# A change to a kernel

A Trainium2 kernel in raw Bass. Each change is traced through the code before it is run; then its result is given, and at the end why.

## The inputs

From the reference program:

~~~python
D_MODEL = 1024
BATCH = 1
SEQ = 512
DEPTH = 2
DEC_BATCH = 8
DEC_SEQ = 16
PAST_LEN = 128
CHUNK = 64
N_EVEN = (DEPTH + 1) // 2
N_ODD = DEPTH // 2
N_HEADS = 8
N_KV_HEADS = 2
Q_PER_KV = N_HEADS // N_KV_HEADS
HEAD_DIM = 64
ATTN_WIDTH = N_HEADS * HEAD_DIM
KV_WIDTH = N_KV_HEADS * HEAD_DIM
WINDOW = 128
WINDOW_CHUNKS = WINDOW // CHUNK
N_BUCKETS = 32
MAX_DISTANCE = 128
CONV_WIDTH = D_MODEL // 2
CONV_K = 3
IN_WIDTH = ATTN_WIDTH + 2 * KV_WIDTH + 3 * CONV_WIDTH
MIX_WIDTH = ATTN_WIDTH + CONV_WIDTH
SPLIT_POINTS = (ATTN_WIDTH, ATTN_WIDTH + KV_WIDTH, ATTN_WIDTH + 2 * KV_WIDTH,
                ATTN_WIDTH + 2 * KV_WIDTH + CONV_WIDTH, ATTN_WIDTH + 2 * KV_WIDTH + 2 * CONV_WIDTH)
POOL_SIZES = (2, 4, 8, 16)
POOL_GROUPS = len(POOL_SIZES)
POOL_GROUP = D_MODEL // POOL_GROUPS
POOL_MAX = max(POOL_SIZES)
D_FF = 2816
EPS = 1e-6
NEG = -1e30
kernel_name = "hybrid_streaming_encoder_step"
_drawn_inputs = setup_inputs
def setup_inputs(seed: int = 0) -> dict:
    key = jax.random.key(seed)
    ks = jax.random.split(key, 20)
    f32 = jnp.float32
    def nrm(k, shape, s):
        return s * jax.random.normal(k, shape, f32)
    lc = min(WINDOW, PAST_LEN)
    return {
        "x_prompt": nrm(ks[0], (BATCH, SEQ, D_MODEL), 1.0),
        "x_sample": nrm(ks[1], (DEC_BATCH, DEC_SEQ, D_MODEL), 1.0),
        "cache_attn_k": nrm(ks[2], (N_EVEN, DEC_BATCH, lc, N_KV_HEADS, HEAD_DIM), 1.0),
        "cache_attn_v": nrm(ks[3], (N_EVEN, DEC_BATCH, lc, N_KV_HEADS, HEAD_DIM), 1.0),
        "cache_conv": nrm(ks[4], (N_EVEN, DEC_BATCH, CONV_K - 1, CONV_WIDTH), 1.0),
        "cache_pool": nrm(ks[5], (N_ODD, DEC_BATCH, POOL_MAX - 1, D_MODEL), 1.0),
        "norm_g": 1.0 + nrm(ks[6], (DEPTH, 3, D_MODEL), 0.05),
        "ffn_w_gate": nrm(ks[7], (DEPTH, 2, D_MODEL, D_FF), D_MODEL ** -0.5),
        "ffn_w_up": nrm(ks[8], (DEPTH, 2, D_MODEL, D_FF), D_MODEL ** -0.5),
        "ffn_w_down": nrm(ks[9], (DEPTH, 2, D_FF, D_MODEL), D_FF ** -0.5),
        "mix_w_in": nrm(ks[10], (N_EVEN, D_MODEL, IN_WIDTH), D_MODEL ** -0.5),
        "mix_w_out": nrm(ks[11], (N_EVEN, MIX_WIDTH, D_MODEL), MIX_WIDTH ** -0.5),
        "conv_w": nrm(ks[12], (N_EVEN, CONV_K, CONV_WIDTH), CONV_K ** -0.5),
        "attn_sinks": nrm(ks[13], (N_EVEN, N_HEADS), 0.5),
        "rel_bias_table": nrm(ks[14], (N_BUCKETS, N_HEADS), 0.5),
        "pool_w": nrm(ks[15], (N_ODD, POOL_GROUPS, POOL_GROUP, POOL_GROUP), POOL_GROUP ** -0.5),
        "pool_scale": 1.0 + nrm(ks[16], (N_ODD, D_MODEL), 0.1),
        "final_norm_g": 1.0 + nrm(ks[17], (D_MODEL,), 0.05),
    }
def setup_inputs(seed=0):
    import zlib
    import numpy as np
    out = dict(_drawn_inputs(seed))
    spreads = {}
    factors = {'attn_sinks': 35.656, 'rel_bias_table': 2.917}
    for name, (base, spread) in spreads.items():
        noise = np.random.default_rng([zlib.crc32(name.encode()), seed]).standard_normal(out[name].shape)
        drawn = base * np.exp(spread * noise) if base else spread * noise
        out[name] = __import__('jax').numpy.asarray(drawn.astype(out[name].dtype))
    for name, factor in factors.items():
        out[name] = (out[name] * factor).astype(out[name].dtype)
    return out
~~~

## The kernel

This version passes the check below. Parts that the changes do not touch are left out, as marked.

~~~python
from contextlib import ExitStack
import numpy as np
import concourse.bass as bass
from concourse import mybir
F32 = mybir.dt.float32
F32R = mybir.dt.float32r
ACT = mybir.ActivationFunctionType
ALU = mybir.AluOpType
AX = mybir.AxisListType
P = 128
D_MODEL, D_FF = 1024, 2816
SEQ, STREAMS, T_NEW = 512, 8, 16
TOKENS = SEQ + STREAMS * T_NEW
# ... lines 14 to 20 stand in the diff
EPS = 1e-6
# ... lines 22 to 27 stand in the diff
IN_CHUNK = {"ffn0": 0, "mix": 22, "ffn1": 31, "ffn2": 53, "pool": 75, "ffn3": 76}
IN_CHUNKS = 98
IN_UNIT = {"ffn0": 0, "mix": 44, "ffn1": 62, "ffn2": 106, "ffn3": 150}
OUT_UNIT = {"ffn0": 0, "mix": 48, "ffn1": 64, "ffn2": 112, "pool": 160, "ffn3": 176}
OUT_CHUNK = {"ffn0": 0, "mix": 24, "ffn1": 32, "ffn2": 56, "ffn3": 80}
# ... lines 33 to 38 stand in the diff
PAIRED = [(a, h) for i in range(4) for h in (0, 1) for a in (2 * i, 2 * i + 1)]
HALVES = [(a, h) for h in (0, 1) for a in range(8)]
MIX_UNITS = [(0, 0), (0, 1)] + [(2 * i + 1 + a, h) for i in range(4) for h in (0, 1) for a in (0, 1)]
ATTN_UNITS = NCHUNK + STREAMS // 2
# ... lines 43 to 48 stand in the diff
def steps(eng, n, body, peel_first=False, peel_last=False):
    lo, hi = int(peel_first), n - int(peel_last)
    if peel_first:
        body(0)
    if hi - lo == 1:
        body(lo)
    elif hi > lo:
        with eng.Fori(lo, hi) as i:
            body(i)
    if peel_last:
        body(n - 1)
def bucket_one_hot():
    out = np.zeros((NBUCKETS, LINE), np.float32)
    for i in range(LINE - 1):
# ... lines 63 to 66 left out
        else:
            b = 8
            while b < 15 and n * n >= 64 * 2 ** (b - 7):
# ... lines 70 to 84 stand in the diff
        def sbuf(name, shape, dt=F32):
            return keep(nc.sbuf_tensor(name, shape, dt))
        def over(name, shape, at, dt=F32):
            return nc.alloc_sbuf_tensor_at(name, shape, dt, offset=at)
        base = -(-nc.sbuf_base // 32) * 32
        a_hi = sbuf("a_hi", [P, 8, TOKENS], F32R)
        a_lo = sbuf("a_lo", [P, 8, TOKENS], F32R)
        out_hi = sbuf("out_hi", [P, 2, 8, P], F32R)
        out_lo = sbuf("out_lo", [P, 2, 8, P], F32R)
        A_HI, A_LO = base, base + 8 * TOKENS * 4
# ... lines 95 to 98 left out
        in_hi = sbuf("in_hi", [P, 2, 2, 8, P], F32R)
# ... lines 100 to 102 left out
        ss = sbuf("ss", [P, 2, HALF])
        rstd = sbuf("rstd", [P, 2, HALF])
        t1 = sbuf("t1", [P, 2, HALF])
        t2 = sbuf("t2", [P, 2, HALF])
        mean_w = sbuf("mean_w", [P, P])
        ident = sbuf("ident", [P, P])
        eps = sbuf("eps", [P, 8])
# ... lines 110 to 115 stand in the diff
        vs_nat = over("vs_nat", [T_NEW, STREAMS, P], arena + 4096)
        ck_t = over("ck_t", [P, STREAMS, P], arena + 8192)
# ... lines 118 to 132 left out
        kv_rows = over("kv_rows", [P, 3, P], A_HI + 18080)
        ck_nat = over("ck_nat", [P, STREAMS, P], A_LO + 12800)
        cconv_nat = over("cconv_nat", [16, CONV_T * P], A_LO + 16896)
        x_nat = over("x_nat", [P, 5, D_MODEL], A_HI)
        vec_nat = over("vec_nat", [V_ROWS, P], A_LO)
        y_nat = over("y_nat", [P, 5, D_MODEL], A_HI)
# ... lines 139 to 155 stand in the diff
        in_landed = [sem(f"in_landed{i}") for i in range(2)]
        out_landed = [sem(f"out_landed{i}") for i in range(2)]
        start_landed = [sem(f"x_landed{i}") for i in range(5)]
        vec_landed, const_landed, line_stored, bias_landed = sem("vec_landed"), sem("const_landed"), sem("line_stored"), sem("bias_landed")
        cache_landed, pool_landed = sem("cache_landed"), sem("pool_landed")
        stored = sem("stored")
        in_hi_done, in_split = sem("in_hi_done"), sem("in_split")
        out_hi_done, out_split = sem("out_hi_done"), sem("out_split")
        in_mm, in_read = sem("in_mm"), sem("in_read")
        gate_scaled, silu_done, hidden_done, hidden_hi, hidden_lo = (
            sem("gate_scaled"), sem("silu_done"), sem("hidden_done"), sem("hidden_hi"), sem("hidden_lo"))
        out_mm, x_updated = sem("out_mm"), sem("x_updated")
        sq_done, ss_done, xg_hi_done, xg_lo_done = sem("sq_done"), sem("ss_done"), sem("xg_hi_done"), sem("xg_lo_done")
        rms_done = sem("rms_done")
        mean_mm, rstd_done, ss_cleared = sem("mean_mm"), sem("rstd_done"), sem("ss_cleared")
        pool_ready, dve_ready = sem("pool_ready"), sem("dve_ready")
# ... lines 172 to 178 stand in the diff
        cache_copied = sem("cache_copied")
        u_cleared, tap0_done, conv_done = sem("u_cleared"), sem("tap0_done"), sem("conv_done")
        branch_done, branch_hi, branch_lo = sem("branch_done"), sem("branch_hi"), sem("branch_lo")
        tail_turned, tail_copied = sem("tail_turned"), sem("tail_copied")
        scores_mm, scores_biased, max_done, exp_done = sem("scores_mm"), sem("scores_biased"), sem("max_done"), sem("exp_done")
# ... lines 184 to 196 stand in the diff
            return t1[:, i]
        def attn_views(t, a):
            if t < NCHUNK:
                dst = a[:, 0:4, t * CHUNK:(t + 1) * CHUNK].rearrange("p (a g) q -> p a g q", a=2)
                src = psum[:, 4:6, 384:512].rearrange("p a (g q) -> p a g q", g=2)
            else:
                s = 2 * (t - NCHUNK)
                dst = a[:, 0:4, SEQ + s * T_NEW:SEQ + (s + 2) * T_NEW].rearrange("p j (s t) -> p s j t", s=2)
                src = psum[:, 4:6, 384:448].rearrange("p s (j t) -> p s j t", j=4)
            return dst, src
        def conv_views(j, half, tap):
            if half == 0:
# ... lines 209 to 216 stand in the diff
            def in_free(n):
                wait(sp, in_split, 2 * n - 2)
# ... lines 219 to 258 left out
            def load_pool():
                n = IN_CHUNK["pool"]
                in_free(n)
                for t in range(2):
                    src = pool_w[0, 2 * t:2 * t + 2].rearrange("g (k p) c -> p (g k) c", p=P)
                    dst = in_raw[:, n % 2, t].rearrange("p (q m) c -> p q (m c)", m=2)
                    sp.dma_start(dst, src).then_inc(in_landed[n % 2], 16)
# ... lines 266 to 272 stand in the diff
                    steps(sp, 3, lambda i: load_ffn_out(phase, layer, which, g, 2 + 2 * i))
                    if g < 2:
# ... lines 275 to 299 left out
            load_ffn("ffn1", 0, 1, start_ffn_in("ffn2", 1, 0), start_ffn_out("ffn2", 1, 0))
            load_ffn("ffn2", 1, 0, pool_then_ffn3, start_ffn_out("ffn3", 1, 1))
# ... lines 302 to 315 stand in the diff
                pe.matmul(dst, w_hi, v_hi, start=first, stop=False)
                pe.matmul(dst, w_hi, v_lo, start=False, stop=False)
                return pe.matmul(dst, w_lo, v_hi, start=False, stop=last)
# ... lines 319 to 324 stand in the diff
                for t in range(2):
                    if t and between:
# ... lines 327 to 331 left out
            def xg_ready(m, half):
                wait(pe, xg_lo_done, 16 * SPLIT_NORM[m] + (16 if half else first_half_count(m)))
            def out_unit(phase, c, d, group_k, v, half, ready):
# ... lines 335 to 341 left out
                last.then_inc(out_mm, 1)
            def ffn(phase, index):
                m = NORM[phase]
                for g, gk in enumerate(GROUPS):
                    f0 = sum(GROUPS[:g])
                    def in_body(i, peeled):
                        n = IN_CHUNK[phase] + f0 + 2 * i
                        u = IN_UNIT[phase] + 2 * f0 + 4 * i
                        for q, (j, half) in enumerate(((0, 0), (1, 0), (0, 1), (1, 1))):
# ... lines 351 to 356 stand in the diff
                        with pe.Fori(1, gk // 2) as i:
# ... lines 358 to 360 left out
                    hidden = 44 * index + 2 * (f0 + gk)
                    def out_body(i):
# ... lines 363 to 370 stand in the diff
            for half in range(2):
                for s, (tile, lo, hi) in enumerate(((0, 0, 128), (1, 0, 128), (2, 0, 64)) if half == 0 else ((2, 64, 128), (3, 0, 128), (4, 0, 128))):
                    pe.wait_ge(start_landed[tile], 16)
                for d in range(KT):
                    i = half * 8 + d
                    wait(pe, x_ready, i - 3)
                    at = 0
# ... lines 378 to 493 left out
            for p, (d, half) in enumerate(PAIRED):
                if p in (0, 2):
                    pe.wait_ge(branch_lo, 6 + 2 * half)
                    pe.wait_ge(attn_lo, ATTN_UNITS)
# ... lines 498 to 546 stand in the diff
                for t in range(2):
                    act.activation(in_hi[:, slot, t], in_raw[:, slot, t], ACT.Copy).then_inc(in_hi_done, 1)
            def out_hi_split(d, landed, k, used):
                wait(act, out_landed[d % 2], landed)
                wait(act, out_mm, used)
                act.activation(out_hi[:, d % 2, 0:k], out_raw[:, d % 2, 0:k], ACT.Copy).then_inc(out_hi_done, 1)
            def toward_norm(m, p, d, half, v):
                if v is not None:
                    act.wait_ge(x_updated, v + 1)
                wait(act, ss_done, 16 * m + p - 1)
                act.activation(sq(p % 2), x[:, d, cols(half)], ACT.Square).then_inc(sq_done, 1)
                if m in SPLIT_NORM:
                    act.activation(xg_hi[:, d, cols(half)], x[:, d, cols(half)], ACT.Copy,
                                   scale=vec[:, bass.ds(8 * m + d, 1)]).then_inc(xg_hi_done, 1)
            def ffn(phase, index):
                after = AFTER[phase]
                for g, gk in enumerate(GROUPS):
# ... lines 564 to 583 left out
                    elif end:
                        steps(act, gk // 2 - 1, in_body)
                        in_body(gk // 2 - 1, False)
# ... lines 587 to 595 stand in the diff
                                j = q - 2
                                if isinstance(i, int) and i == 3 and g == 2:
# ... lines 598 to 608 stand in the diff
                if tile == 0:
# ... lines 610 to 614 left out
            act.activation(vec[:, :], psum[:, 7, 0:V_ROWS], ACT.Copy).then_inc(vec_ready, 1)
            act.wait_ge(vec_ready, 1)
            def start_tile(i):
                half, d = i // 8, i % 8
                act.wait_ge(x_turned, i + 1)
                act.activation(x[:, d, cols(half)], psum[:, i % 4, 0:HALF], ACT.Copy).then_inc(x_ready, 1)
# ... lines 621 to 624 left out
            in_hi_split(0, 0, 0, False)
# ... lines 626 to 633 stand in the diff
            ffn("ffn0", 0)
# ... lines 635 to 719 left out
            act.activation(conv_rows[:, :], psum[0:18, 7, :], ACT.Copy).then_inc(tail_copied, 1)
            for p, (d, half) in enumerate(PAIRED):
                toward_norm(NORM["ffn1"], p, d, half, OUT_UNIT["mix"] + p)
                if half:
                    if d < 6:
# ... lines 725 to 762 stand in the diff
                for t in range(2):
                    wait(dve, in_hi_done, split + t + 1)
                    dve.tensor_tensor(in_lo[:, slot, t], in_raw[:, slot, t], in_hi[:, slot, t].bitcast(F32), ALU.subtract).then_inc(in_split, 1)
            def out_lo_split(slot, c, k):
                wait(dve, out_hi_done, c + 1)
                dve.tensor_tensor(out_lo[:, slot, 0:k], out_raw[:, slot, 0:k], out_hi[:, slot, 0:k].bitcast(F32), ALU.subtract).then_inc(out_split, 1)
            def toward_norm(m, p, d, half):
                wait(dve, sq_done, 16 * m + p + 1)
# ... lines 771 to 776 stand in the diff
                    dve.scalar_tensor_tensor(xg_lo[:, d, cols(half)], x[:, d, cols(half)], vec[:, bass.ds(8 * m + d, 1)],
                                             xg_hi[:, d, cols(half)].bitcast(F32), ALU.mult, ALU.subtract).then_inc(xg_lo_done, 1)
            def update_x(v, d, half, bank, scale):
                wait(dve, out_mm, v + 1)
# ... lines 781 to 790 stand in the diff
                for g, gk in enumerate(GROUPS):
# ... lines 792 to 818 left out
                    elif phase == "ffn3" and g == 2:
                        steps(dve, gk // 2 - 1, in_body)
# ... lines 821 to 842 stand in the diff
            dve.memset(ss[:, 1], 0.0).then_inc(ss_cleared, 1)
            dve.memset(stats[:], 0.0).then_inc(dve_ready, 1)
            dve.wait_ge(vec_ready, 1)
            for i in range(16):
                toward_norm(0, i, i % 8, i // 8)
# ... lines 848 to 855 stand in the diff
            def bias_scores(t):
# ... lines 857 to 978 left out
            for p, (d, half) in enumerate(PAIRED):
# ... lines 980 to 1050 stand in the diff
            pool.wait_ge(ident_cleared, 1)
            pool.affine_select(out=ident[:], in_=ident[:], compare_op=ALU.not_equal, fill=1.0, base=0,
# ... lines 1053 to 1079 left out
            for t in range(ATTN_UNITS):
                n = min(t + 1, 3) * CHUNK if t < NCHUNK else PAST + T_NEW
                pool.wait_ge(inv_done, t + 1)
                for q in range(4 if t < NCHUNK else 2):
                    rows = probs[:, q // 2, q % 2, 1:1 + n]
                    last = pool.tensor_scalar(rows, rows, stats[:, 2, q:q + 1], None, ALU.mult)
                last.then_inc(probs_done, 1)
# ... lines 1087 to 1128 stand in the diff
OUTPUTS = [(1, SEQ, D_MODEL), (STREAMS, T_NEW, D_MODEL), (1, 1, WINDOW, 2, HD), (1, 1, WINDOW, 2, HD), (1, 1, 2, 512),
# ... lines 1130 to 1140 left out
    for i, shape in enumerate(OUTPUTS):
# ... lines 1142 to 1145 left out
~~~

## The check

Each version is built for the chip and then run in the instruction-level simulator with its race detector on. The run must end, and the outputs must be finite and agree with the reference within bounds. A version can fail by a data race, a semaphore race, a deadlock, NaN or inf, wrong values, a read of memory that it has not written, or a refusal by the build. The simulator fills memory that was never written with NaN and refuses most reads of bytes that still belong to an earlier tile. The race detector takes semaphore waits and drains, with what follows from them, as order. Queue order serves between TensorE's matmuls and transposes, except in the row-tile case below; on another engine it does not order a compute instruction's write after an earlier compute instruction's read, whatever the distance. It also counts as data races, when nothing orders them, two engines on one PSUM bank and 32-partition quadrant, reads included; two matmuls from different row tiles of one tiling mode into one bank and quadrant; and two Pool instructions in which different Q7 cores both read or both write the same 16 partitions, the cores being counted from each operand's start partition. A wait on an engine's compute instruction covers its earlier compute instructions. Most reads of SBUF or PSUM bytes last written under another tensor's name are refused, padding included.

## Change 1, to the kernel above

~~~diff
--- before.py
+++ after.py
@@ -14,7 +14,7 @@
 HALF = TOKENS // 2
 KT = D_MODEL // P
 FT = D_FF // P
-GROUPS = (8, 8, 6)
+GROUPS = (6, 8, 8)
 CHUNK, WINDOW, HD = 64, 128, 64
 NCHUNK = SEQ // CHUNK
 PAST = 128
@@ -22,6 +22,7 @@
 SCALE = HD ** -0.5
 POOL_SIZES = (2, 4, 8, 16)
 HIST = 15
+BAND = 4 * P + 16
 NBUCKETS = 32
 LINE = 256
 CONV_T = 4
@@ -33,6 +34,7 @@
 OUT_LANDED = {"ffn0": (0, 16), "mix": (192, 48), "ffn1": (384, 16), "ffn2": (576, 16), "ffn3": (768, 16)}
 NORM = {"ffn0": 0, "mix": 1, "ffn1": 2, "ffn2": 3, "pool": 4, "ffn3": 5, "end": 6}
 SPLIT_NORM = {0: 0, 1: 1, 2: 2, 3: 3, 5: 4}
+ROWS_NORM = {4: 0, 6: 1}
 AFTER = {"ffn0": "mix", "mix": "ffn1", "ffn1": "ffn2", "ffn2": "pool", "pool": "ffn3", "ffn3": "end"}
 V_SCALE, V_CONV, V_ROWS = 56, 64, 76
 MIX_CHUNKS = [("kv", 0), ("q", 0), ("q", 1), ("conv", 0), ("conv", 1), ("conv", 2), ("conv", 3), ("gate", 0), ("gate", 1)]
@@ -43,6 +45,8 @@
 ATTN_FROM = 4
 def first_half_count(m):
     return 8 if m in (0, 5) else 14
+def first_k(phase):
+    return 8 if phase == "mix" else GROUPS[0]
 def wait(eng, sem, value):
     if not isinstance(value, int) or value > 0:
         eng.wait_ge(sem, value)
@@ -70,15 +74,23 @@
                 b += 1
         out[b + (16 if rel > 0 else 0), i] = 1.0
     return out
-def inverse_counts():
-    t = np.arange(16)
-    return np.stack([1.0 / np.minimum(t + 1, w) for w in POOL_SIZES]).astype(np.float32)
+def pooling_bands():
+    out = np.zeros((P, len(POOL_SIZES), BAND), np.float32)
+    r, c = np.arange(P)[:, None], np.arange(P)[None, :]
+    for i, w in enumerate(POOL_SIZES):
+        near = (c - r >= 0) & (c - r < w)
+        out[:, i, 0:P] = near / w - (r == c)
+        out[:, i, P:2 * P] = near / np.minimum(c + 1, w) - (r == c)
+        out[:, i, 2 * P:3 * P] = (near & (r // T_NEW == c // T_NEW)) / w - (r == c)
+        out[:, i, 3 * P:4 * P] = ((r // HIST == c // T_NEW) & (c % T_NEW - (r % HIST - HIST) < w)) / w
+        out[:, i, 4 * P:4 * P + 15] = (P + c[:, :15] - r < w) / w
+    return out
 def build(nc, ins, outs):
     (x_prompt, x_sample, cache_k, cache_v, cache_conv, cache_pool, norm_g, w_gate, w_up, w_down, w_in, w_out,
      conv_w, sinks, bias_table, pool_w, pool_scale, final_g) = ins
     (y_prompt, y_sample, new_k_p, new_v_p, new_conv_p, new_pool_p, new_k_s, new_v_s, new_conv_s, new_pool_s) = outs
     one_hot_dram = nc.inline_tensor(bucket_one_hot(), name="bucket_one_hot").ap()
-    inv_count_dram = nc.inline_tensor(inverse_counts(), name="inverse_counts").ap()
+    bands_dram = nc.inline_tensor(pooling_bands(), name="pooling_bands").ap()
     line_dram = nc.dram_tensor("bias_lines", (8, CHUNK, LINE), F32, kind="Internal").ap()
     with ExitStack() as stack:
         keep = stack.enter_context
@@ -110,6 +122,7 @@
         vec = sbuf("vec", [P, V_ROWS])
         sink_p = sbuf("sink_p", [P, 2, 2, 1])
         sink_s = sbuf("sink_s", [P, 1])
+        row_rstd = sbuf("row_rstd", [P, 8])
         stats = sbuf("stats", [P, 3, 4])
         arena = -(-nc.sbuf_base // 32) * 32
         v_nat = over("v_nat", [P, NCHUNK, P], arena)
@@ -139,17 +152,11 @@
         one_hot = over("one_hot", [NBUCKETS, LINE], A_LO + 512)
         table = over("table", [NBUCKETS, 8], A_LO + 1536)
         line = over("line", [8, LINE], A_LO + 1568)
-        hp_p = over("hp_p", [P, KT, HIST + SEQ], arena)
-        hp_s = over("hp_s", [P, KT, STREAMS, HIST + T_NEW], arena + 16864)
+        h_rows = over("h_rows", [P, 5, D_MODEL], arena)
+        h_hist = over("h_hist", [STREAMS * HIST, D_MODEL], arena + 20480)
         XG_HI, XG_LO = OUT_HI + 16384 + 20480, OUT_HI + 16384 + 2 * 20480
-        cpool_nat = over("cpool_nat", [STREAMS * HIST, D_MODEL], XG_HI)
-        inv_count = over("inv_count", [P, 4, 16], XG_LO)
-        fresh = over("fresh", [P, 2, 16], XG_LO + 256)
-        diff = over("diff", [P, 2, 2, HALF], XG_LO + 384)
-        win = over("win", [P, 2, 2, HALF + HIST], XG_LO + 5504)
-        win_s = over("win_s", [P, 2, 2, STREAMS, HIST + T_NEW], XG_LO + 10880)
-        pool_rows = over("pool_rows", [STREAMS * HIST, 2, D_MODEL], XG_HI + 4096)
-        h_tail = over("h_tail", [P, KT, STREAMS * HIST], XG_HI + 12288)
+        bands = over("bands", [P, len(POOL_SIZES), BAND], XG_HI)
+        xg = over("xg", [P, KT, TOKENS], XG_LO)
         psum = keep(nc.psum_tensor("psum", [P, 8, 512], F32))
         def sem(name):
             return keep(nc.semaphore(name))
@@ -172,7 +179,6 @@
         vec_turned, vec_ready = sem("vec_turned"), sem("vec_ready")
         x_turned, x_ready = sem("x_turned"), sem("x_ready")
         line_mm, line_ready = sem("line_mm"), sem("line_ready")
-        y_ready, y_turned, y_copied = sem("y_ready"), sem("y_turned"), sem("y_copied")
         u_done, tap1_done, tail_kept = sem("u_done"), sem("tap1_done"), sem("tail_kept")
         kv_turned, kv_copied = sem("kv_turned"), sem("kv_copied")
         vs_turned, ck_turned, cconv_turned = sem("vs_turned"), sem("ck_turned"), sem("cconv_turned")
@@ -184,13 +190,10 @@
         max_found, ident_cleared = sem("max_found"), sem("ident_cleared")
         inv_done, probs_done, probs_turned, probs_copied = sem("inv_done"), sem("probs_done"), sem("probs_turned"), sem("probs_copied")
         values_mm, attn_hi, attn_lo = sem("values_mm"), sem("attn_hi"), sem("attn_lo")
-        h_tail_ready = sem("h_tail_ready")
-        h_ready, pool_hist, pool_hist_mm, pool_step = sem("h_ready"), sem("pool_hist"), sem("pool_hist_mm"), sem("pool_step")
-        win_done, win_s_done, diff_s_done = sem("win_done"), sem("win_s_done"), sem("diff_s_done")
-        diff_done, diff_hi, diff_lo = sem("diff_done"), sem("diff_hi"), sem("diff_lo")
+        band_mm, band_hi, band_lo = sem("band_mm"), sem("band_hi"), sem("band_lo")
+        xg_done, row_sums_mm, row_rms_done, row_rstd_done = sem("xg_done"), sem("row_sums_mm"), sem("row_rms_done"), sem("row_rstd_done")
+        rows_turned, rows_left, rows_right = sem("rows_turned"), sem("rows_left"), sem("rows_right")
         kv_stored, conv_stored, rows_stored = sem("kv_stored"), sem("conv_stored"), sem("rows_stored")
-        y_copied_b = sem("y_copied_b")
-        rows_turned, rows_copied = sem("rows_turned"), sem("rows_copied")
         def cols(half, lo=0, hi=HALF):
             return slice(half * HALF + lo, half * HALF + hi)
         def sq(i):
@@ -209,8 +212,6 @@
                 return [(conv_y[:, j, 0:HALF], u_p[:, j % 2, tap:tap + HALF])]
             return [(conv_y[:, j, HALF:SEQ], u_p[:, j % 2, HALF + tap:SEQ + tap]),
                     (conv_y[:, j, SEQ:].rearrange("p (s t) -> p s t", s=STREAMS), u_s[:, j % 2, :, tap:tap + T_NEW])]
-        def g_level(level):
-            return {1: 0, 2: 1, 4: 0, 8: 1, 16: 0}[level]
         block = keep(nc.Block())
         @block.sync
         def _(sp):
@@ -266,7 +267,7 @@
             def load_ffn(phase, layer, which, next_in, next_out):
                 for g in range(3):
                     f0 = sum(GROUPS[:g]) + 2
-                    n_in = 4 if g < 2 else 2
+                    n_in = GROUPS[g] // 2 - (g == 2)
                     steps(sp, n_in, lambda i: load_ffn_in(phase, layer, which, f0 + 2 * i))
                     if g == 2:
                         next_in()
@@ -302,14 +303,14 @@
             load_one_in("ffn3", 1, 1, 1)
             load_ffn("ffn3", 1, 1, lambda: None, lambda: None)
             for tile in range(5):
-                sp.wait_ge(y_copied, tile + 1)
-                sp.wait_ge(y_copied_b, tile + 1)
+                sp.wait_ge(rows_left, 5 + tile + 1)
+                sp.wait_ge(rows_right, 5 + tile + 1)
                 dst = y_prompt[0, tile * P:(tile + 1) * P] if tile < 4 else y_sample.rearrange("s t d -> (s t) d")
                 sp.dma_start(dst, y_nat[:, tile]).then_inc(stored, 16)
             sp.wait_ge(stored, 16 * 5)
             sp.wait_ge(conv_stored, 16 * 2)
             sp.wait_ge(kv_stored, 16 * 4)
-            sp.wait_ge(rows_stored, 16 * 2)
+            sp.wait_ge(rows_stored, 16 * 9)
         @block.tensor
         def _(pe):
             def product(dst, w_hi, w_lo, v_hi, v_lo, first, last):
@@ -319,6 +320,21 @@
             def norm_mean(m, half):
                 wait(pe, ss_done, 16 * m + (16 if half else first_half_count(m)))
                 pe.matmul(psum[:, 6 + half, 0:HALF], mean_w[:], ss[:, half], start=True, stop=True).then_inc(mean_mm, 1)
+            def row_sums(r, tiles):
+                m = NORM[("pool", "end")[r]]
+                wait(pe, ss_done, 16 * m + (14 if tiles[0] == 0 else 16))
+                for tile in tiles:
+                    last = pe.matmul(psum[:, 6, tile:tile + 1], ss[:].rearrange("p a t -> p (a t)")[:, tile * P:(tile + 1) * P],
+                                     mean_w[:, 0:1], start=True, stop=True)
+                last.then_inc(row_sums_mm, 1)
+            def turn_rows(r, tile):
+                wait(pe, xg_done, 16 * r + (14 if tile < 2 else 16))
+                wait(pe, rows_left, 5 * r + tile - 1)
+                wait(pe, rows_right, 5 * r + tile - 1)
+                for d in range(KT):
+                    last = pe.transpose(psum[:, 2 * (tile % 2) + d // 4, (d % 4) * P:(d % 4 + 1) * P],
+                                        xg[:, d, tile * P:(tile + 1) * P], ident[:, :])
+                last.then_inc(rows_turned, 1)
             def in_unit(phase, n, slot, j, u, half, between=None):
                 wait(pe, in_split, 2 * n + 2)
                 wait(pe, in_read, u - 1)
@@ -351,6 +367,8 @@
                             if peeled and g == 0 and j == 0:
                                 xg_ready(m, half)
                                 norm_mean(m, half)
+                            if peeled and index == 3 and q == 1:
+                                pe.wait_ge(x_updated, OUT_UNIT["ffn3"])
                             in_unit(phase, n + j, (IN_CHUNK[phase] + j) % 2, q % 2, u + q, half)
                     if g == 0:
                         in_body(0, True)
@@ -363,8 +381,13 @@
                         c = OUT_CHUNK[phase] + 8 * g + 2 * i
                         v = OUT_UNIT[phase] + 16 * g + 4 * i
                         for q, (j, half) in enumerate(((0, 0), (1, 0), (0, 1), (1, 1))):
+                            if rows is not None and isinstance(i, int) and i == 3 and q == 3:
+                                row_sums(rows, (0, 1))
+                                turn_rows(rows, 0)
+                                turn_rows(rows, 1)
                             out_unit(phase, c + j, j, gk, v + q, half, (hidden_lo, hidden - 2 + 2 * half) if j == 0 else None)
-                    steps(pe, 4, out_body, peel_first=(index == 0 and g == 0))
+                    rows = ROWS_NORM.get(NORM[AFTER[phase]]) if g == 2 else None
+                    steps(pe, 4, out_body, peel_first=(index == 0 and g == 0), peel_last=rows is not None)
             pe.wait_ge(pool_ready, 1)
             pe.wait_ge(vec_landed, 16 * 4)
             pe.transpose(psum[:, 7, 0:V_ROWS], vec_nat[:, :], ident[0:V_ROWS, 0:V_ROWS]).then_inc(vec_turned, 1)
@@ -498,49 +521,59 @@
                 out_unit("mix", OUT_CHUNK["mix"] + d, d, 8, OUT_UNIT["mix"] + p, half, None)
             ffn("ffn1", 1)
             ffn("ffn2", 2)
-            m = NORM["pool"]
-            norm_mean(m, 0)
-            norm_mean(m, 1)
+            row_sums(0, (2, 3, 4))
+            for tile in (2, 3, 4):
+                turn_rows(0, tile)
             pe.wait_ge(pool_landed, 16 * 2)
-            for d in range(KT):
-                last = pe.transpose(psum[:, d // 4, (d % 4) * P:(d % 4) * P + STREAMS * HIST],
-                                    cpool_nat[:, d * P:(d + 1) * P], ident[0:STREAMS * HIST, 0:STREAMS * HIST])
-            last.then_inc(pool_hist_mm, 1)
-            pe.wait_ge(pool_hist, 2)
-            pe.wait_ge(h_tail_ready, 1)
-            for d in range(KT):
-                pe.transpose(psum[0:HIST, d // 4, (d % 4) * P:(d % 4 + 1) * P], hp_p[:, d, SEQ:SEQ + HIST], ident[:, :])
-                last = pe.transpose(psum[0:STREAMS * HIST, 2 + d // 4, (d % 4) * P:(d % 4 + 1) * P], h_tail[:, d, :], ident[:, :])
-            last.then_inc(rows_turned, 1)
+            pe.wait_ge(rows_left, 5)
+            pe.wait_ge(rows_right, 5)
+            pe.wait_ge(x_updated, OUT_UNIT["pool"])
+            for i in range(2 * KT):
+                g, half, d = i // 4, i // 2 % 2, 2 * (i // 4) + i % 2
+                wait(pe, band_lo, i - 3)
+                dst = psum[:, 4 + (i + 2) % 4]
+                c = slice(d * P, d * P + P)
+                own, first, new, old = (bands[:, g, k * P:(k + 1) * P] for k in range(4))
+                spill = bands[:, g, 4 * P:4 * P + 15]
+                if half == 0:
+                    parts = [(0, first, 0), (1, own, 128), (2, own[:, 0:64], 256), (0, spill, 128), (1, spill, 256)]
+                else:
+                    parts = [(2, own[:, 64:128], 0), (3, own, 64), (4, new, 192), (2, spill, 64)]
+                for q, (tile, band, at) in enumerate(parts):
+                    last = pe.matmul(dst[:, at:at + band.shape[1]], h_rows[:, tile, c], band, start=(q == 0), stop=(half == 0 and q == 4))
+                if half:
+                    last = pe.matmul(dst[:, 192:320], h_hist[:, c], old[0:STREAMS * HIST], start=False, stop=True)
+                last.then_inc(band_mm, 1)
             n = IN_CHUNK["pool"]
             pe.wait_ge(in_split, 2 * n + 2)
             for p, (d, half) in enumerate(HALVES):
                 v = OUT_UNIT["pool"] + p
                 wait(pe, x_updated, v - 1)
-                pe.wait_ge(diff_lo, 4 * half + d // 2 + 1)
+                pe.wait_ge(band_lo, min(4 * (d // 2) + 2 * half + 2, 16))
                 for k in range(2):
                     block_at = ((d // 2) * 2 + k) * 2 + d % 2
-                    last = product(psum[:, 4 + p % 2, 0:HALF], in_hi[:, n % 2, block_at // 8, block_at % 8],
+                    last = product(psum[:, 2 + p % 2, 0:HALF], in_hi[:, n % 2, block_at // 8, block_at % 8],
                                    in_lo[:, n % 2, block_at // 8, block_at % 8],
                                    a_hi[:, (d // 2) * 2 + k, cols(half)], a_lo[:, (d // 2) * 2 + k, cols(half)], k == 0, k == 1)
                 last.then_inc(out_mm, 1)
             ffn("ffn3", 3)
-            m = NORM["end"]
-            norm_mean(m, 0)
-            norm_mean(m, 1)
-            for tile in range(5):
-                pe.wait_ge(y_ready, 8 if tile < 2 else 16)
-                wait(pe, y_copied, tile - 1)
-                wait(pe, y_copied_b, tile - 1)
-                for d in range(KT):
-                    last = pe.transpose(psum[:, 2 * (tile % 2) + d // 4, (d % 4) * P:(d % 4 + 1) * P],
-                                        x[:, d, tile * P:(tile + 1) * P], ident[:, :])
-                last.then_inc(y_turned, 1)
+            row_sums(1, (2, 3, 4))
+            for tile in (2, 3, 4):
+                turn_rows(1, tile)
         @block.scalar
         def _(act):
             def rms(m, half):
-                act.wait_ge(mean_mm, 2 * m + half + 1)
+                act.wait_ge(mean_mm, 2 * SPLIT_NORM[m] + half + 1)
                 act.activation(rstd[:, half], psum[:, 6 + half, 0:HALF], ACT.Sqrt, bias=eps[:, 0:1]).then_inc(rms_done, 1)
+            def row_rms(r, part):
+                act.wait_ge(row_sums_mm, 2 * r + part + 1)
+                c = slice(0, 2) if part == 0 else slice(2, 5)
+                act.activation(row_rstd[:, c], psum[:, 6, c], ACT.Sqrt, bias=eps[:, 0:1]).then_inc(row_rms_done, 1)
+            def rows_out(r, tile):
+                act.wait_ge(rows_turned, 5 * r + tile + 1)
+                act.wait_ge(row_rstd_done, 2 * r + (1 if tile < 2 else 2))
+                act.activation((h_rows, y_nat)[r][:, tile, 0:512], psum[:, 2 * (tile % 2)], ACT.Copy,
+                               scale=row_rstd[:, tile:tile + 1]).then_inc(rows_left, 1)
             def in_hi_split(slot, n_by_two, used, after_q):
                 wait(act, in_landed[slot], 32 * (n_by_two + 1) + 32 * after_q)
                 wait(act, in_mm, used)
@@ -587,9 +620,16 @@
                     else:
                         steps(act, gk // 2, in_body, peel_last=(index == 0 and g == 2))
                     landed0, per = OUT_LANDED[phase]
+                    rows = ROWS_NORM.get(NORM[after]) if g == 2 else None
                     def out_body(i):
                         v = OUT_UNIT[phase] + 16 * g + 4 * i
                         for q in range(4):
+                            if rows is not None and isinstance(i, int) and i == 3 and q == 3:
+                                if rows == 0:
+                                    act.wait_ge(conv_stored, 16 * 2)
+                                row_rms(rows, 0)
+                                rows_out(rows, 0)
+                                rows_out(rows, 1)
                             if g == 2:
                                 toward_norm(NORM[after], 4 * i + q, 2 * i + q % 2, q // 2, v + q)
                             if q >= 2:
@@ -598,11 +638,11 @@
                                     if after == "mix" or after == "end":
                                         continue
                                     nxt = "ffn3" if after == "pool" else after
-                                    out_hi_split(j, OUT_LANDED[nxt][0] + OUT_LANDED[nxt][1], 8, v + q + 1)
+                                    out_hi_split(j, OUT_LANDED[nxt][0] + OUT_LANDED[nxt][1], first_k(nxt), v + q + 1)
                                 else:
                                     k = gk if not (isinstance(i, int) and i == 3) else GROUPS[g + 1]
                                     out_hi_split(j, landed0 + per * (4 * g + i + 2), k, v + q + 1)
-                    steps(act, 4, out_body, peel_last=g > 0)
+                    steps(act, 4, out_body, peel_last=g != 1)
             for tile in range(5):
                 src = x_prompt[0, tile * P:(tile + 1) * P] if tile < 4 else x_sample.rearrange("s t d -> (s t) d")
                 act.dma_start(x_nat[:, tile], src).then_inc(start_landed[tile], 16)
@@ -626,8 +666,8 @@
             for i in range(8, 16):
                 start_tile(i)
             in_hi_split(1, 0, 0, False)
-            out_hi_split(0, 16, 8, 0)
-            out_hi_split(1, 16, 8, 0)
+            out_hi_split(0, 16, GROUPS[0], 0)
+            out_hi_split(1, 16, GROUPS[0], 0)
             act.wait_ge(line_mm, 1)
             act.activation(line[:, :], psum[0:8, 5, 0:LINE], ACT.Copy).then_inc(line_ready, 1)
             act.wait_ge(dve_ready, 1)
@@ -725,38 +765,25 @@
                         landed = OUT_LANDED["mix"][0] + 48 * ((d + 2) // 2 + 1)
                     else:
                         landed = OUT_LANDED["ffn1"][0] + 16
-                    out_hi_split(d, landed, 8, OUT_UNIT["mix"] + p + 1)
+                    out_hi_split(d % 2, landed, 8 if d < 6 else GROUPS[0], OUT_UNIT["mix"] + p + 1)
             ffn("ffn1", 1)
             ffn("ffn2", 2)
-            rms(NORM["pool"], 0)
-            rms(NORM["pool"], 1)
-            act.wait_ge(conv_stored, 16 * 2)
-            act.wait_ge(pool_hist_mm, 1)
-            for b in range(2):
-                act.activation(hp_s[:, 4 * b:4 * b + 4, :, 0:HIST],
-                               psum[:, b].rearrange("p (a c) -> p a c", a=4)[:, :, 0:STREAMS * HIST].rearrange("p a (s t) -> p a s t", s=STREAMS),
-                               ACT.Copy).then_inc(pool_hist, 1)
-            act.wait_ge(rows_turned, 1)
-            act.activation(pool_rows[0:HIST, 0], psum[0:HIST, 0:2], ACT.Copy).then_inc(rows_copied, 1)
-            act.activation(pool_rows[:, 1], psum[0:STREAMS * HIST, 2:4], ACT.Copy).then_inc(rows_copied, 1)
-            for i in range(8):
-                half, g = i // 4, i % 4
-                act.wait_ge(diff_done, i + 1)
-                if half:
-                    act.wait_ge(diff_s_done, g + 1)
-                act.activation(a_hi[:, 2 * g:2 * g + 2, cols(half)], diff[:, i % 2], ACT.Copy).then_inc(diff_hi, 1)
-            act.wait_ge(rows_stored, 16 * 2)
+            row_rms(0, 1)
+            for tile in (2, 3, 4):
+                rows_out(0, tile)
+            for i in range(2 * KT):
+                half, d = i // 2 % 2, 2 * (i // 4) + i % 2
+                act.wait_ge(band_mm, i + 1)
+                act.activation(a_hi[:, d, cols(half)], psum[:, 4 + (i + 2) % 4, 0:HALF], ACT.Copy).then_inc(band_hi, 1)
             for p, (d, half) in enumerate(HALVES):
                 toward_norm(NORM["ffn3"], p, d, half, OUT_UNIT["pool"] + p)
             n = IN_CHUNK["pool"]
             wait(act, out_mm, OUT_UNIT["pool"] + 16)
             in_hi_split(n % 2, (n + 2) // 2, 0, True)
             ffn("ffn3", 3)
-            rms(NORM["end"], 0)
-            rms(NORM["end"], 1)
-            for tile in range(5):
-                act.wait_ge(y_turned, tile + 1)
-                act.activation(y_nat[:, tile, 0:512], psum[:, 2 * (tile % 2)], ACT.Copy).then_inc(y_copied, 1)
+            row_rms(1, 1)
+            for tile in (2, 3, 4):
+                rows_out(1, tile)
         @block.vector
         def _(dve):
             def in_lo_split(slot, split):
@@ -771,6 +798,8 @@
                 wait(dve, ss_done, 16 * m + p)
                 dve.wait_ge(ss_cleared, 2 * m + 2)
                 dve.tensor_tensor(ss[:, half], ss[:, half], sq(p % 2), ALU.add).then_inc(ss_done, 1)
+                if m in ROWS_NORM:
+                    dve.tensor_scalar(xg[:, d, cols(half)], x[:, d, cols(half)], vec[:, bass.ds(8 * m + d, 1)], None, ALU.mult).then_inc(xg_done, 1)
                 if m in SPLIT_NORM:
                     sm = SPLIT_NORM[m]
                     wait(dve, xg_hi_done, 16 * sm + p + 1)
@@ -781,10 +810,19 @@
                 dve.scalar_tensor_tensor(x[:, d, cols(half)], psum[:, bank, 0:HALF], scale, x[:, d, cols(half)],
                                          ALU.mult, ALU.add).then_inc(x_updated, 1)
             def norm_factor(m, half):
-                dve.wait_ge(rms_done, 2 * m + half + 1)
+                dve.wait_ge(rms_done, 2 * SPLIT_NORM[m] + half + 1)
                 dve.reciprocal(rstd[:, half], rstd[:, half]).then_inc(rstd_done, 1)
                 dve.memset(ss[:, half], 0.0).then_inc(ss_cleared, 1)
-                dve.wait_ge(rstd_done, 2 * m + half + 1)
+                dve.wait_ge(rstd_done, 2 * SPLIT_NORM[m] + half + 1)
+            def row_factor(r, part):
+                dve.wait_ge(row_rms_done, 2 * r + part + 1)
+                c = slice(0, 2) if part == 0 else slice(2, 5)
+                dve.reciprocal(row_rstd[:, c], row_rstd[:, c]).then_inc(row_rstd_done, 1)
+                dve.wait_ge(row_rstd_done, 2 * r + part + 1)
+            def rows_out(r, tile):
+                dve.wait_ge(rows_turned, 5 * r + tile + 1)
+                dve.tensor_scalar((h_rows, y_nat)[r][:, tile, 512:1024], psum[:, 2 * (tile % 2) + 1], row_rstd[:, tile:tile + 1],
+                                  None, ALU.mult).then_inc(rows_right, 1)
             def ffn(phase, index):
                 m, after = NORM[phase], AFTER[phase]
                 dve.wait_ge(ss_done, 16 * m + 16)
@@ -821,22 +859,29 @@
                         in_body(gk // 2 - 1, split=False)
                     else:
                         steps(dve, gk // 2, in_body)
+                    rows = ROWS_NORM.get(NORM[after]) if g == 2 else None
                     def out_body(i):
                         v = OUT_UNIT[phase] + 16 * g + 4 * i
                         for q in range(4):
                             half, b = q // 2, q % 2
+                            if rows is not None and isinstance(i, int) and i == 3 and q == 3:
+                                if rows == 0:
+                                    dve.wait_ge(conv_stored, 16 * 2)
+                                row_factor(rows, 0)
+                                rows_out(rows, 0)
+                                rows_out(rows, 1)
                             update_x(v + q, 2 * i + b, half, 4 + b, 0.5)
-                            if g == 2:
-                                toward_norm(NORM[after], 4 * i + q, 2 * i + b, half)
                             if half:
                                 last = isinstance(i, int) and i == 3
                                 if last and g == 2:
                                     if after not in ("mix", "end"):
                                         nxt = "ffn3" if after == "pool" else after
-                                        out_lo_split(b, OUT_CHUNK[nxt] + b, 8)
+                                        out_lo_split(b, OUT_CHUNK[nxt] + b, first_k(nxt))
                                 else:
                                     out_lo_split(b, OUT_CHUNK[phase] + 8 * g + 2 * i + 2 + b, GROUPS[g + 1] if last else gk)
-                    steps(dve, 4, out_body, peel_last=g > 0)
+                            if g == 2:
+                                toward_norm(NORM[after], 4 * i + q, 2 * i + b, half)
+                    steps(dve, 4, out_body, peel_last=g != 1)
             dve.memset(mean_w[:], 1.0 / D_MODEL)
             dve.memset(eps[:], EPS)
             dve.memset(ss[:, 0], 0.0).then_inc(ss_cleared, 1)
@@ -848,8 +893,8 @@
                 if i == 7:
                     in_lo_split(0, 0)
             in_lo_split(1, 2)
-            out_lo_split(0, 0, 8)
-            out_lo_split(1, 1, 8)
+            out_lo_split(0, 0, GROUPS[0])
+            out_lo_split(1, 1, GROUPS[0])
             ffn("ffn0", 0)
             def keys(t):
                 return min(t + 1, 3) * CHUNK if t < NCHUNK else PAST + T_NEW
@@ -980,71 +1025,26 @@
                 update_x(OUT_UNIT["mix"] + p, d, half, 4 + d % 2, 1.0)
                 toward_norm(NORM["ffn1"], p, d, half)
                 if half:
-                    out_lo_split(d % 2, OUT_CHUNK["mix"] + d + 2, 8)
+                    out_lo_split(d % 2, OUT_CHUNK["mix"] + d + 2, 8 if d < 6 else GROUPS[0])
             ffn("ffn1", 1)
             ffn("ffn2", 2)
-            m = NORM["pool"]
-            g_of = lambda mm, d: vec[:, 8 * mm + d:8 * mm + d + 1]
-            for half in range(2):
-                norm_factor(m, half)
-                if half == 0:
-                    dve.wait_ge(conv_stored, 16 * 2)
-                    dve.memset(hp_p[:, :, 0:HIST], 0.0)
-                for d in range(KT):
-                    if half == 0:
-                        dve.scalar_tensor_tensor(hp_p[:, d, HIST:HIST + HALF], x[:, d, 0:HALF], g_of(m, d), rstd[:, 0],
-                                                 ALU.mult, ALU.mult).then_inc(h_ready, 1)
-                    else:
-                        w = SEQ - HALF
-                        dve.scalar_tensor_tensor(hp_p[:, d, HIST + HALF:], x[:, d, HALF:SEQ], g_of(m, d), rstd[:, 1, 0:w], ALU.mult, ALU.mult)
-                        dve.scalar_tensor_tensor(hp_s[:, d, :, HIST:], x[:, d, SEQ:].rearrange("p (s t) -> p s t", s=STREAMS), g_of(m, d),
-                                                 rstd[:, 1, w:].rearrange("p (s t) -> p s t", s=STREAMS), ALU.mult, ALU.mult).then_inc(h_ready, 1)
-            dve.wait_ge(h_ready, 16)
-            dve.wait_ge(pool_landed, 16 * 2)
-            wins = 0
-            for i in range(8):
-                half, g = i // 4, i % 4
-                w = POOL_SIZES[g]
-                t0, nt = (0, HALF) if half == 0 else (HALF, SEQ - HALF)
-                tiles = slice(2 * g, 2 * g + 2)
-                src, level, size = hp_p[:, tiles, t0 + 16 - w:t0 + HIST + nt], 1, nt + w - 1
-                while level < w:
-                    size -= level
-                    dst = win[:, g_level(level), :, 0:size]
-                    dve.tensor_tensor(dst, src[:, :, 0:size], src[:, :, level:level + size], ALU.add).then_inc(win_done, 1)
-                    wins += 1
-                    dve.wait_ge(win_done, wins)
-                    src, level = dst, 2 * level
-                wait(dve, diff_lo, i - 1)
-                h = hp_p[:, tiles, HIST + t0:HIST + t0 + nt]
-                first = 16 if half == 0 else 0
-                if first:
-                    for t in range(2):
-                        dve.tensor_tensor(fresh[:, t], src[:, t, 0:16], inv_count[:, g], ALU.mult)
-                for t in range(2):
-                    last = dve.scalar_tensor_tensor(diff[:, i % 2, t, first:nt], src[:, t, first:nt], 1.0 / w, h[:, t, first:nt], ALU.mult, ALU.subtract)
-                if first:
-                    last.then_inc(win_done, 1)
-                    wins += 1
-                    dve.wait_ge(win_done, wins)
-                    last = dve.tensor_tensor(diff[:, i % 2, :, 0:16], fresh[:], h[:, :, 0:16], ALU.subtract)
-                last.then_inc(diff_done, 1)
-                dve.wait_ge(diff_done, i + 1)
-                dve.wait_ge(diff_hi, i + 1)
-                dve.tensor_tensor(a_lo[:, tiles, cols(half)], diff[:, i % 2], a_hi[:, tiles, cols(half)].bitcast(F32), ALU.subtract).then_inc(diff_lo, 1)
+            row_factor(0, 1)
+            dve.memset(ss[:], 0.0).then_inc(ss_cleared, 2)
+            for tile in (2, 3, 4):
+                rows_out(0, tile)
+            for i in range(2 * KT):
+                half, d = i // 2 % 2, 2 * (i // 4) + i % 2
+                dve.wait_ge(band_hi, i + 1)
+                dve.tensor_tensor(a_lo[:, d, cols(half)], psum[:, 4 + (i + 2) % 4, 0:HALF], a_hi[:, d, cols(half)].bitcast(F32),
+                                  ALU.subtract).then_inc(band_lo, 1)
             for p, (d, half) in enumerate(HALVES):
-                update_x(OUT_UNIT["pool"] + p, d, half, 4 + p % 2, vec[:, V_SCALE + d:V_SCALE + d + 1])
+                update_x(OUT_UNIT["pool"] + p, d, half, 2 + p % 2, vec[:, V_SCALE + d:V_SCALE + d + 1])
                 toward_norm(NORM["ffn3"], p, d, half)
             in_lo_split(IN_CHUNK["pool"] % 2, 2 * (IN_CHUNK["pool"] + 2))
             ffn("ffn3", 3)
-            m = NORM["end"]
-            for half in range(2):
-                norm_factor(m, half)
-                for d in range(KT):
-                    dve.scalar_tensor_tensor(x[:, d, cols(half)], x[:, d, cols(half)], g_of(m, d), rstd[:, half], ALU.mult, ALU.mult).then_inc(y_ready, 1)
-            for tile in range(5):
-                dve.wait_ge(y_turned, tile + 1)
-                dve.tensor_copy(y_nat[:, tile, 512:1024], psum[:, 2 * (tile % 2) + 1]).then_inc(y_copied_b, 1)
+            row_factor(1, 1)
+            for tile in (2, 3, 4):
+                rows_out(1, tile)
         @block.gpsimd
         def _(pool):
             pool.memset(ident[:], 0.0).then_inc(ident_cleared, 1)
@@ -1087,42 +1087,15 @@
             pool.wait_ge(tail_copied, 1)
             pool.dma_start(new_conv_p[0, 0], conv_rows[0:2, :]).then_inc(conv_stored, 16)
             pool.dma_start(new_conv_s[0].rearrange("s t c -> (s t) c"), conv_rows[2:18, :]).then_inc(conv_stored, 16)
-            pool.wait_ge(out_mm, OUT_UNIT["pool"])
-            pool.dma_start(cpool_nat[:, :], cache_pool[0].rearrange("s t c -> (s t) c")).then_inc(pool_landed, 16)
-            pool.dma_start(inv_count[:, :, :].rearrange("p a b -> p (a b)"),
-                           bass.AP(inv_count_dram.tensor, 0, [[0, P], [1, 64]])).then_inc(pool_landed, 16)
-            pool.wait_ge(h_ready, 16)
-            pool.tensor_copy(h_tail[:, :, :].rearrange("p k (s t) -> p k s t", s=STREAMS), hp_s[:, :, :, T_NEW:]).then_inc(h_tail_ready, 1)
-            pool.wait_ge(pool_hist, 2)
-            wins = 0
-            for g in range(4):
-                w = POOL_SIZES[g]
-                level, size = 1, T_NEW + w - 1
-                wait(pool, diff_s_done, g)
-                srcs = [hp_s[:, 2 * g + t, :, 16 - w:] for t in range(2)]
-                while level < w:
-                    size -= level
-                    dsts = [win_s[:, g_level(level), t, :, 0:size] for t in range(2)]
-                    for t in range(2):
-                        last = pool.tensor_tensor(dsts[t], srcs[t][:, :, 0:size], srcs[t][:, :, level:level + size], ALU.add)
-                    last.then_inc(win_s_done, 1)
-                    wins += 1
-                    pool.wait_ge(win_s_done, wins)
-                    srcs, level = dsts, 2 * level
-                for t in range(2):
-                    last = pool.tensor_scalar(win_s[:, g_level(w), t, :, 0:T_NEW], srcs[t][:, :, 0:T_NEW], 1.0 / w, None, ALU.mult)
-                last.then_inc(win_s_done, 1)
-                wins += 1
-                pool.wait_ge(win_s_done, wins)
-                pool.wait_ge(diff_lo, g + 3)
-                for t in range(2):
-                    last = pool.tensor_tensor(diff[:, g % 2, t, SEQ - HALF:].rearrange("p (s t) -> p s t", s=STREAMS),
-                                              win_s[:, g_level(w), t, :, 0:T_NEW], hp_s[:, 2 * g + t, :, HIST:], ALU.subtract)
-                last.then_inc(diff_s_done, 1)
-                if g == 0:
-                    pool.wait_ge(rows_copied, 2)
-                    pool.dma_start(new_pool_p[0, 0], pool_rows[0:HIST, 0]).then_inc(rows_stored, 16)
-                    pool.dma_start(new_pool_s[0].rearrange("s t c -> (s t) c"), pool_rows[:, 1]).then_inc(rows_stored, 16)
+            pool.wait_ge(out_mm, OUT_UNIT["ffn2"] + 33)
+            pool.wait_ge(conv_stored, 16 * 2)
+            pool.dma_start(h_hist[:, :], cache_pool[0].rearrange("s t c -> (s t) c")).then_inc(pool_landed, 16)
+            pool.dma_start(bands[:, :, :], bands_dram).then_inc(pool_landed, 16)
+            pool.wait_ge(rows_left, 5)
+            pool.wait_ge(rows_right, 5)
+            pool.dma_start(new_pool_p[0, 0], h_rows[P - HIST:P, 3]).then_inc(rows_stored, 16)
+            for i in range(STREAMS):
+                pool.dma_start(new_pool_s[0, i], h_rows[i * T_NEW + 1:(i + 1) * T_NEW, 4]).then_inc(rows_stored, 16)
 INPUTS = ["x_prompt", "x_sample", "cache_attn_k", "cache_attn_v", "cache_conv", "cache_pool", "norm_g", "ffn_w_gate",
           "ffn_w_up", "ffn_w_down", "mix_w_in", "mix_w_out", "conv_w", "attn_sinks", "rel_bias_table", "pool_w",
           "pool_scale", "final_norm_g"]
~~~

### Trace

1. Hunks in order.
- `GROUPS` (8,8,6) to (6,8,8); `BAND`, `ROWS_NORM`, `first_k` added; `pooling_bands` replaces `inverse_counts`.
- Buffers: `row_rstd` new; `h_rows` and `h_hist` in the arena; `bands` at XG_HI; `xg` at XG_LO; the window buffers go.
- Semaphores: `band_*`, `xg_done`, `row_*`, `rows_turned/left/right` replace `h_ready`, `diff_*`, `win_*`, `y_*`.
- SP: `n_in`, final waits, `rows_stored` 16*9.
- PE: `row_sums` (bank 6), `turn_rows` (banks 0-3), both also in the last out step of ffn2 and ffn3; band matmuls in banks 4-7; pool product moved to banks 2, 3; an `x_updated` wait in ffn3.
- ACT: `row_rms`, `rows_out`; `rms` counts by `SPLIT_NORM`; out splits by `first_k`.
- DVE: `xg` written in `toward_norm`, `row_factor`, `rows_out`, band low part, `ss` memset with an increment of 2.
- Pool: history and bands loads, nine stores from `h_rows`.

2. Group counts. SP: `n_in` is 3, 4, 3, with f0 = 2, 8, 16, so pairs 2,4,6 / 8,10,12,14 / 16,18,20; with pair 0 that is all 22 chunks. Within an FFN, output splits change width only from group 0 to 1 (6 to 8), which `peel_last=g != 1` covers, together with the change to the next phase after group 2. The bodies that choose DMA widths are left out.

3. Norm counters. `mean_mm`, `rms_done` and `rstd_done` are now counted over norms 0,1,2,3,5, as `SPLIT_NORM` numbers them 0..4. `ss_cleared` starts at 2, reaches 10 after four norm factors, which `2 * m + 2` asks for m=4; the memset with 2 makes 12 for m=5, and ffn3 makes 14 for m=6. The increment of 2 on a compute instruction is stated nowhere as refused; the Trainium skill speaks of increments by 1. It stays a small doubt.

4. Does the last out step of ffn2 deadlock? At i=3, q=3 PE runs `row_sums(rows, (0, 1))`, waiting `ss_done` 64+14 = 78. In PAIRED order p=12, 13 are (6,0), (7,0), so 14 sums finish half 0. DVE issues p=13's norm at q=1 without needing PE q=3. DVE at q=2 goes through `out_lo_split`, whose `out_hi_done` comes from ACT at q=2, after ACT's p=14 square, which needs `ss_done` of only 77. Then PE sums, ACT `row_rms`, DVE `row_factor`, ACT and DVE `rows_out`. PE's `turn_rows` asks `xg_done` 14, which DVE has given. No cycle.

5. Bank 6 twice. ACT reads `psum[:, 6, 0:2]`, and PE later writes columns 2..4. PE waits `ss_done` 80; DVE's p=15 add follows `row_factor`, which waited `row_rms_done`. Ordered. Columns 256..383 of the flattened `ss` cross the halves at 320, and the wait is for 16 there. Closed.

6. `xg` and `bands` overlays. `xg` is 8*640*4 = 20480 bytes at XG_LO, and DVE writes it after `out_mm` of a g=2 out unit, so PE's input products of ffn2 are finished: TensorE's matmuls complete in order by the Trainium skill's TensorE page. `bands` is 4*528*4 = 8448 bytes at XG_HI, loaded after `out_mm` 145, the first g=2 out unit. In the pool phase ACT writes `xg_hi` over it only after `x_updated` of a pool product, which PE issues after all band matmuls. Closed.

7. Band matmuls. i=0..3 use banks 6, 7, 4, 5. Bank 6's last reader, `row_rms(0, 1)`, precedes `rows_left` 5; banks 4 and 5 are covered by `x_updated` 160. Reuse at i=4 waits `band_lo` 1. Within a bank only q=0 has `start`; by the Trainium skill's PSUM page it clears the bits of the whole bank, later columns overwrite first and then accumulate. Half 0: tiles at 0, 128, 256, spills at 128 and 256. Half 1: token 320 is column 0, tile 3 at 64, tile 4 at 192, spill of tile 2 at 64, history at 192..319. All 320 columns are written. The band formulas give mean minus h, the first tile dividing by min(c+1, w), streams separated by `r // T_NEW`, and 120 history rows. Values agree with the removed code.

8. Pool product waits `min(4*(d//2)+2*half+2, 16)`: group g, half h finishes at i = 4g+2h+1, so the count is exact. Banks 2, 3 were read by `rows_out` before `rows_left/right` 5. ffn3's second in unit waits `x_updated` 176 before those banks are used again. Closed.

9. Output stores. `h_rows[113:128, 3]` is tokens 497..511; each stream stores rows 1..15 of its 16 in tile 4. 1 + 8 DMAs give `rows_stored` 144. `h_rows` is 20480 bytes and `h_hist` 4096, 24576 in all, against an old end at 16864+7936 = 24800. `conv_stored` is waited for before ACT, DVE and Pool write there.

10. The same early rows in ffn3. `rows_out(1, 0)` and `rows_out(1, 1)` write `y_nat`, not `h_rows`. `y_nat = over("y_nat", [P, 5, D_MODEL], A_HI)` shares all 20480 bytes with `a_hi`. Who still reads `a_hi` then? PE in `out_body`, i=3, q=3 issues `row_sums`, `turn_rows(1, 0)`, `turn_rows(1, 1)` and only then `out_unit(phase, c + j, j, gk, v + q, half, ...)` with j=1, half=1, gk=8. The body of `out_unit` is left out, but the right operand of the FFN's output is the hidden half: `hidden_hi/hidden_lo` gate it and the printed out products of pool read `a_hi`/`a_lo`.

11. Could hidden live elsewhere? The printed sizes: a_hi, a_lo 40960; out_hi, out_lo 16384; the 20480 block after them, XG_HI and XG_LO 61440; in_hi 16384, with in_raw and in_lo of the same shape 49152; ss, rstd, t1, t2 10240; an arena above 24000. That is over 202000 of the about 212992 usable bytes, without out_raw, so another 40960-byte hidden pair cannot fit.

12. Bytes. `a_hi[:, 0, cols(1)]` is bytes 1280..2559 of A_HI, k=1 is 3840..5119, k=2 is 6400..7679. `y_nat[:, 0, 0:512]` by ACT is 0..2047, the DVE part 2048..4095, tile 1 4096..8191. They overlap in k=0, 1 and 2.

13. Is there an order? ACT waits `rows_turned` 5+0+1 = 6 and `row_rstd_done` 3. PE raises `rows_turned` on the transposes, before the q=3 products. DVE waits the same. Neither waits `out_mm` of unit v+3: DVE's `update_x(v + q...)` with that wait stands after `rows_out`, and ACT's `toward_norm` waits on `x_updated` after it too. PE's q=3 products wait for nothing that ACT or DVE raises after writing. So ACT's and DVE's writes and PE's reads of the hidden activations have no order. The r=0 case is safe, since `h_rows` is in the arena.

14. Weighing: the earlier phases close, up to the end of ffn3. There the write of `y_nat` tiles 0 and 1 against PE's last half-1 product on `a_hi` is unordered on every schedule. If the writes win, the product would also read bytes renamed or changed, a secondary symptom. The increment of 2 is only a remote doubt. The forecast is a data race in SBUF between `rows_out(1, 0)` and PE's last FFN product.

Verdict before the run: it fails with a data race (chance of passing: 5 in 100).

### Result

The version failed with a data race.

~~~text
RaceCondition: Single-core race (core 0)
WRITE(y_nat_71) without proper synchronization with prior op READ(a_hi) which is PE instruction #14457, but this WRITE is only synchronized with PE instructions through #14446.
Prior Instruction I-8485 :  PE Matmult out=[dt.float32@psum_set+2560:[[4096, 128], [1, 320]]] in=[dt.float32r@a_hi_set+320:[[5120, 128], [1, 320]], dt.float32r@out_lo_set+1024:[[2048, 128], [1, 128]]] start_tensor_calc=False stop_tensor_calc=False tile_size=(128, 128) tile_position=(0, 0) 
Current Instruction I-10857 : ACT Activation wait:S[row_rstd_done]>=3 out=[dt.float32@y_nat_71_set:[[5120, 128], [1, 512]]] in=[dt.float32@psum_set:[[4096, 128], [1, 512]], 0, dt.float32@row_rstd_set:[[8, 128], [1, 1]], 0] func=ActivationFunctionType.Copy  update:S[rows_left]++1
~~~

## Trying a fix

Steps 12 and 13 found it: ACT's I-10857 writes `y_nat` tile 0 over `a_hi`, which PE's #14457 reads, ordered only through #14446. Both `rows_out` writers need `out_mm` 224 first. Waiting in ACT and DVE keeps PE's early turns.

~~~diff
--- before.py
+++ after.py
@@ -628,4 +628,6 @@
                                 if rows == 0:
                                     act.wait_ge(conv_stored, 16 * 2)
+                                else:
+                                    act.wait_ge(out_mm, v + 4)
                                 row_rms(rows, 0)
                                 rows_out(rows, 0)
@@ -868,4 +870,6 @@
                                 if rows == 0:
                                     dve.wait_ge(conv_stored, 16 * 2)
+                                else:
+                                    dve.wait_ge(out_mm, v + 4)
                                 row_factor(rows, 0)
                                 rows_out(rows, 0)
~~~

At i=3, `v + 4` is 176+32+12+4 = 224, the last output product of ffn3, so every read of `a_hi` precedes both halves of the `y_nat` writes. The new risk is a deadlock: PE's last product likely needs only `x_updated` of earlier units, which DVE gives before q=3, and the early turns need `xg_done` 30, already given. No printed wait closes a cycle, so a pass is likely. Chance of passing: 90 in 100.

The patched version passed the check.

The run confirms that the `out_mm` waits remove the race and bring no deadlock; no chip ran this version. They cure the fault. Standing before `row_rms` and `row_factor`, they also hold back work that touches no `a_hi`, and give up its overlap and that of the first two row copies with the last product. Another place is PE: in ffn3, the q=3 `out_unit` issued before `row_sums`. The forecast's account of that product's waits guesses at the left-out body of `out_unit`.

## Why change 1 failed

The deciding rule is the check's: accesses by two engines to shared bytes, one a write, must be ordered. Before the change, `y_nat` was written only after `y_turned`, whose transposes PE issued after the whole of `ffn("ffn3", 3)`. The Trainium skill's architecture page calls unsynced concurrent access a real hazard, so a chip could multiply overwritten hidden values (not run).

The trace in hindsight. The forecast was right. Steps 10, 12 and 13 decided it: the `y_nat` overlay, the shared bytes and the missing wait.

Step 3 says `ss_cleared` "reaches 10 after four norm factors". Each `norm_factor` call adds 1, so from 2 it takes eight calls, two for each of four norms.

Steps 10, 11 and 13 rested on left-out lines: the body of `out_unit`, the home of the hidden half and the shape of `in_raw`. The message's `a_hi` operand settles the hidden home. The doubt over `then_inc(ss_cleared, 2)` is settled for the check, since the patched version keeps that line and passes.

To carry over. When output copies are moved ahead of the last matmuls of a phase, check which buffer their destination overlays and whether the copy waits for the last reader of those bytes. If the destination is moved, check the readers of its new place, stores included.
